# A change to a kernel

A Trainium2 kernel in raw Bass. Each change is traced through the code before it is run; then its result is given, and at the end why.

## The inputs

From the reference program:

~~~python
D_MODEL = 1024
BATCH = 1
SEQ = 2048
DEPTH = 1
CHUNK = 64
Q_BLOCK = 128
EPS = 1e-6
N_HEADS_A = 8
N_KV_A = 2
HEAD_DIM = 64
ROT_DIM = HEAD_DIM // 4
ROPE_THETA = 500000.0
N_IDX_HEADS = 8
IDX_DIM = 32
IDX_ROT_DIM = IDX_DIM // 4
TOPK_MAX = 256
WIDTH_A = N_HEADS_A * HEAD_DIM
POOL_WINDOWS = (2, 4, 8, 16)
N_POOL_GROUPS = 4
POOL_GROUP_DIM = 128
WIDTH_B = N_POOL_GROUPS * POOL_GROUP_DIM
N_BRANCHES = 2
SPLIT_SIZES = (
    WIDTH_A,
    N_KV_A * HEAD_DIM,
    N_KV_A * HEAD_DIM,
    N_IDX_HEADS * IDX_DIM,
    IDX_DIM,
    N_IDX_HEADS,
    WIDTH_A,
    WIDTH_B,
    WIDTH_B,
    N_BRANCHES * D_MODEL,
)
D_IN = int(sum(SPLIT_SIZES))
SPLIT_POINTS = [int(s) for s in np.cumsum(SPLIT_SIZES)[:-1]]
N_Q_HEADS = 8
N_KV_HEADS = 2
GQ = N_Q_HEADS // N_KV_HEADS
WINDOW = 128
BLOCK = 128
ROPE_THETA_2 = 10000.0
D_A = N_Q_HEADS * HEAD_DIM
D_KV = N_KV_HEADS * HEAD_DIM
CHUNK_2 = 128
N_GROUPS = 4
D_B = D_MODEL // 2
GROUP_W = D_B // N_GROUPS
NEG = -1e30
def setup_inputs(seed=0):
    out = dict(first_inputs(seed))
    for name, value in second_inputs(seed + 1).items():
        if name != "x":
            out[name + "_2"] = value
    return out
def setup_inputs(seed=0):
    import zlib
    import numpy as np
    out = dict(_drawn_inputs(seed))
    spreads = {}
    factors = {'norm_g': 5.422,
     'merge_bias': 8.0,
     'q_norm_g': 8.0,
     'k_norm_g': 8.0,
     'g_post_2': 33.744,
     'sinks_2': 200.0,
     'ln_v_g_2': 64.0,
     'ln_v_b_2': 200.0,
     'b_ada_2': 8.0,
     'g_pre_2': 8.0,
     'b_s_2': 33.89,
     'w_proj_a_2': 6.49}
    for name, (base, spread) in spreads.items():
        noise = np.random.default_rng([zlib.crc32(name.encode()), seed]).standard_normal(out[name].shape)
        drawn = base * np.exp(spread * noise) if base else spread * noise
        out[name] = __import__('jax').numpy.asarray(drawn.astype(out[name].dtype))
    for name, factor in factors.items():
        out[name] = (out[name] * factor).astype(out[name].dtype)
    return out
~~~

## The kernel

This version passes the check below. Parts that the changes do not touch are left out, as marked.

~~~python
from contextlib import ExitStack
import numpy as np
import concourse.bass as bass
from concourse import mybir
ALU = mybir.AluOpType
ACT = mybir.ActivationFunctionType
F32 = mybir.dt.float32
F32R = mybir.dt.float32r
BF16 = mybir.dt.bfloat16
F16 = mybir.dt.float16
I32 = mybir.dt.int32
U32 = mybir.dt.uint32
AX = mybir.AxisListType.X
DS = bass.ds
P = 128
SEQ = 2048
D = 1024
T = SEQ // P
KD = D // P
BANK = 512
# ... lines 21 to 36 left out
Q2, K2, V2, ZA2, UB2, VB2, ZB2, GA2 = 0, 512, 640, 768, 1280, 1792, 2304, 2816
# ... lines 38 to 43 left out
    for theta, half in FREQS:
        out.append(np.float32(theta) ** (-np.arange(half, dtype=np.float32) / np.float32(half)))
    return [float(v) for v in np.concatenate(out)]
class Counter:
    def __init__(self, eng, sem, base=0):
        self.eng, self.sem, self.base, self.n = eng, sem, base, 0
    def __call__(self, ins):
        ins.then_inc(self.sem, 1)
        self.n += 1
        self.eng.wait_ge(self.sem, self.base + self.n)
def f32(ap):
    return ap.bitcast(F32)
# ... lines 56 to 62 left out
def constants(c, sb, sem):
# ... lines 64 to 91 left out
    def rows_waited(eng):
        eng.wait_ge(rows_loaded, 16 * 7)
# ... lines 94 to 117 left out
    def angles(dve):
# ... lines 119 to 137 left out
        nc.vector.sem_inc(ang_ready, 1)
# ... lines 139 to 156 left out
def modulation(c, sb, ps, sem):
# ... lines 158 to 167 left out
    col = ps("col", [P, BANK])
    gate = ps("gate", [P, 2, BANK])
    c_loaded, w_loaded, w_free = sem("c_loaded"), [sem("wada_even"), sem("wada_odd")], sem("wada_free")
# ... lines 171 to 178 left out
    def load_chunk(sp, n):
        if n >= 2:
            sp.wait_ge(w_free, n - 1)
        sp.dma_start(wada[:, n % 2, :, :], c.w_ada_2[0, :, n * BANK:(n + 1) * BANK].rearrange("(k p) n -> p k n", p=P)
                     ).then_inc(w_loaded[n % 2], 16)
# ... lines 184 to 189 left out
    def product(pe, n):
        if n == 0:
            pe.wait_ge(c_ready, 1)
        pe.wait_ge(w_loaded[n % 2], 16 * (n // 2 + 1))
        if n < 4:
            for j in range(4):
                for k in range(KD):
                    last = nc.tensor.matmul(col[:, 4 * n + j:4 * n + j + 1], wada[:, n % 2, k, j * P:(j + 1) * P],
# ... lines 198 to 203 left out
    def combine(dve):
        step = Counter(dve, ada_chain)
        dve.wait_ge(w_free, CHUNKS_ADA)
        step(nc.vector.tensor_tensor(bada[:], bada[:], col[:, 0:2 * KD], ALU.add))
        nc.vector.tensor_copy(c.ada_b[:], bada[:, 0:KD])
        nc.vector.scalar_tensor_tensor(out=c.ada_a[:], in0=bada[:, KD:2 * KD], scalar=1.0, in1=gpre[:], op0=ALU.add, op1=ALU.mult)
# ... lines 210 to 216 stand in the diff
        for offset, stage in stages:
            t = u - offset
            if 0 <= t < T:
                stage(t, t % 2, t // 2)
    for u in range(first):
        step(u)
        if u == 1 and weights:
            weights()
        if u == 2 and later:
            later()
    if eng is not None:
        with eng.Fori(0, turns) as i:
            for u in (first, first + 1):
                for offset, stage in stages:
                    t = u - offset
                    stage(i * 2 + t, t % 2, i + t // 2)
    else:
        for u in range(first, first + 2 * turns):
# ... lines 235 to 240 stand in the diff
    sb, ps, sem = c.alloc(stack, "t2" if second else "t1")
    x_dram = c.x1 if second else c.x
    w_dram = c.w_in_2 if second else c.w_in
    hT_dram = c.hT
# ... lines 245 to 248 left out
        half = HD // 2
    else:
        pieces = [(0, 0, 3 * THIRD)]
        banks = [(b * THIRD, b * BANK, THIRD) for b in range(3)]
# ... lines 253 to 258 stand in the diff
    w_lo = sb("w_lo", [P, KD, width], F32R)
    x_in = sb("x_in", [P, 2, D], F32)
    xs = sb("xs", [P, 2, D], F32)
# ... lines 262 to 265 left out
    hT = sb("hT_slot", [P, 2, 2, KD, P], F32R)
# ... lines 267 to 296 left out
    w_loaded = [sem(f"w_loaded{k}") for k in range(KD)]
    w_hi_done, w_lo_done = sem("w_hi"), sem("w_lo")
    setup, setup_dve, setup_pe = sem("setup"), sem("setup_dve"), sem("setup_pe")
    x_loaded = [sem("x_even"), sem("x_odd")]
    h_stored, out_stored = [sem("hs_even"), sem("hs_odd")], [sem("os_even"), sem("os_odd")]
    v_stored = [sem("vs_even"), sem("vs_odd")]
    names = ["ss_done", "ms_done", "rms_done", "xs_done", "xT_done", "h_done", "hi_done", "lo_done", "proj_done", "pj_done",
             "msh_done", "qn_done", "pack_hi", "lo_dve", "lo_pool", "turned_a", "turned_b", "out_act_a", "out_dve_a",
             "out_dve_b"]
    names += ["mean_done", "var_done", "vr_done", "vn_done", "vnhi_done"] if second else \
        ["sq_done", "ssh_done", "rh_done", "out_act_b"]
    s = {n: sem(n) for n in names}
# ... lines 309 to 314 stand in the diff
        eng.wait_ge(s[name], t + 1 + SEED - depth)
    def cos(t, lo, n, heads):
        return spread(c.cos[:].rearrange("p t f -> p (t f)")[:, DS(t * NF + lo, n)], 1, heads)
    def sin(t, lo, n, heads):
        return spread(c.sin[:].rearrange("p t f -> p (t f)")[:, DS(t * NF + lo, n)], 1, heads)
    def rotate(step, x, tmp, t, lo, n, heads):
        a, b = x[:, :, 0:n], x[:, :, n:2 * n]
        cs, sn = cos(t, lo, n, heads), sin(t, lo, n, heads)
# ... lines 323 to 326 left out
        nc.vector.tensor_tensor(a, tmp[:, 0], tmp[:, 1], ALU.subtract)
# ... lines 328 to 332 left out
    with nc.Block() as block:
        @block.sync
        def _(sp):
# ... lines 336 to 350 left out
            for k in range(KD):
                for src, dst, n in pieces:
                    sp.dma_start(w_raw[:, k, dst:dst + n],
                                 w_dram[0, k * P:(k + 1) * P, src:src + n]).then_inc(w_loaded[k], 16)
# ... lines 355 to 363 left out
            def store_h(t, slot, used):
                sp.wait_ge(s["lo_done"], t + 1 + SEED)
                sp.dma_start(hT_dram[:, :, :, DS(t * P, P)].rearrange("j k p t -> p j k t"),
                             f32(hT[:, slot])).then_inc(h_stored[slot], 16)
            def store_v(t, slot, used):
# ... lines 369 to 376 left out
            def store_turned(t, slot, used):
# ... lines 378 to 388 left out
                else:
                    sp.dma_start(c.kiT[:, DS(row, P)], f32(kiT[:, slot])).then_inc(out_stored[slot], 16)
# ... lines 391 to 398 stand in the diff
                sp.wait_ge(h_stored[slot], 16 * T // 2)
                sp.wait_ge(v_stored[slot], 16 * T // 2)
                sp.wait_ge(out_stored[slot], 16 * STORES * T // 2)
        @block.gpsimd
        def _(pool):
            for name in names:
                nc.gpsimd.sem_inc(s[name], SEED)
# ... lines 406 to 445 left out
            def pack_low(t, slot, used):
# ... lines 447 to 450 left out
                for g in range(NKV):
                    last = nc.gpsimd.tensor_tensor(k_pack[:, g, 1], spread(qn[:, slot, NH + g, :], 1, 2), f32(k_pack[:, g, 0]),
                                                   ALU.subtract)
                last.then_inc(s["lo_pool"], 1)
            if second:
                pipeline(pool, [(SCALE, inverse_norm), (H, h_low), (PACK, pack_low), (HEADS, head_norms)], setup_masks)
            else:
                pipeline(pool, [(SCALE, inverse_norm), (HEADS, head_norms), (H, h_low), (PACK, pack_low)], setup_masks)
        @block.scalar
        def _(act):
            def split_weights():
                for k in range(KD):
                    act.wait_ge(w_loaded[k], 16 * len(pieces))
                    nc.scalar.activation(w_hi[:, k, :], w_raw[:, k, :], ACT.Copy).then_inc(w_hi_done, 1)
            def setup_high():
                if second:
                    act.wait_ge(setup_pe, 1)
# ... lines 468 to 473 stand in the diff
                reuse(act, "xT_done", t, 2)
                nc.scalar.activation(xs[:, slot, :], x_in[:, slot, :], ACT.Square, scale=D ** -0.5, accum_out=ss[:, slot:slot + 1]
                                     ).then_inc(s["ss_done"], 1)
            def h_high(t, slot, used):
                done(act, "h_done", t)
                reuse(act, "proj_done", t, 2)
                if not (isinstance(used, int) and used == 0):
                    act.wait_ge(h_stored[slot], used * 16)
                nc.scalar.activation(hT[:, slot, 0], h32[:], ACT.Copy).then_inc(s["hi_done"], 1)
            def projected(t, slot, used):
                done(act, "proj_done", t)
# ... lines 485 to 495 left out
            def head_squares(t, slot, used):
# ... lines 497 to 507 left out
            def pack_high(t, slot, used):
# ... lines 509 to 520 left out
                if not second:
                    qi = pj[:, slot, QI1:KI1].rearrange("p (h w) -> p h w", h=IH)
                    nc.scalar.activation(qi_pack[:, :, :, 0, :], spread(qi, 2, 2), ACT.Copy)
                    last = nc.scalar.activation(ki_pack[:, 0], spread(pj[:, slot, KI1:WI1], 1, 2), ACT.Copy)
                last.then_inc(s["pack_hi"], 1)
            def spatial_high(t, slot, used):
                done(act, "vn_done", t)
                reuse(act, "turned_b", t, 1)
                nc.scalar.activation(vn[:, 0], gv[:], ACT.Copy).then_inc(s["vnhi_done"], 1)
            def turned_q(t, slot, used):
                done(act, "turned_a", t)
                if not (isinstance(used, int) and used == 0):
                    act.wait_ge(out_stored[slot], used * 16 * STORES)
                nc.scalar.activation(qT[:, slot], pk_ps[:, 0:NH, :], ACT.Copy).then_inc(s["out_act_a"], 1)
            def turned_qi(t, slot, used):
                done(act, "turned_b", t)
# ... lines 537 to 543 stand in the diff
        @block.vector
        def _(dve):
            if not second:
                frequencies(dve)
            def split_weights():
                for k in range(KD):
                    dve.wait_ge(w_hi_done, k + 1)
                    nc.vector.tensor_tensor(w_lo[:, k, :], w_raw[:, k, :], f32(w_hi[:, k, :]),
                                            ALU.subtract).then_inc(w_lo_done, 1)
            def setup_low():
                if second:
                    dve.wait_ge(setup_pe, 2)
                    nc.vector.tensor_tensor(wsT[:, 1], pk_ps[:, 0:4, :], f32(wsT[:, 0]), ALU.subtract).then_inc(setup_pe, 1)
# ... lines 557 to 562 stand in the diff
                reuse(dve, "xT_done", t, 2)
                nc.vector.tensor_scalar(xs[:, slot, :], x_in[:, slot, :], rms[:, slot:slot + 1], None, ALU.mult
                                        ).then_inc(s["xs_done"], 1)
            def h(t, slot, used):
                step = Counter(dve, chain_h, t * N_H)
                done(dve, "xT_done", t)
                reuse(dve, "lo_done", t, 1)
                if second:
                    step(nc.vector.tensor_tensor(h32[:], xT_ps[:], spread(c.ada_a[:], 2, P), ALU.mult))
                    nc.vector.tensor_tensor(h32[:], h32[:], spread(c.ada_b[:], 2, P), ALU.add
                                            ).then_inc(s["h_done"], 1)
                else:
                    if isinstance(t, int) and t == 0:
                        wait_gcol(dve)
                    nc.vector.tensor_tensor(h32[:], xT_ps[:], spread(c.gcol[:], 2, P), ALU.mult
                                            ).then_inc(s["h_done"], 1)
# ... lines 579 to 582 left out
            def heads(t, slot, used):
# ... lines 584 to 604 left out
                else:
# ... lines 606 to 617 left out
                    nc.vector.sem_inc(s["qn_done"], 1)
# ... lines 619 to 626 left out
            def pack_low(t, slot, used):
# ... lines 628 to 630 left out
                if second:
                    nc.vector.tensor_tensor(q_pack[:, :, 1, :], qs[:, 0:NH, :], f32(q_pack[:, :, 0, :]), ALU.subtract)
                    done(dve, "vnhi_done", t)
                    nc.vector.tensor_tensor(vn[:, 1], gv[:], f32(vn[:, 0]), ALU.subtract).then_inc(s["lo_dve"], 1)
                else:
                    nc.vector.tensor_tensor(q_pack[:, :, 1, :], qs[:, 0:NH, :], f32(q_pack[:, :, 0, :]), ALU.subtract)
                    qi3 = pj[:, slot, QI1:KI1].rearrange("p (h w) -> p h w", h=IH)
                    nc.vector.tensor_tensor(qi_pack[:, :, :, 1, :], spread(qi3, 2, 2), f32(qi_pack[:, :, :, 0, :]),
                                            ALU.subtract)
                    nc.vector.tensor_tensor(ki_pack[:, 1], spread(pj[:, slot, KI1:WI1], 1, 2), f32(ki_pack[:, 0]),
                                            ALU.subtract).then_inc(s["lo_dve"], 1)
            def turned_k(t, slot, used):
                done(dve, "turned_a", t)
# ... lines 644 to 646 left out
            def turned_rest(t, slot, used):
                done(dve, "turned_b", t)
                if second:
                    nc.vector.tensor_tensor(svT[:, slot], pk_ps[:, 0:4, :], bs_row[:], ALU.add
                                            ).then_inc(s["out_dve_b"], 1)
                else:
# ... lines 653 to 659 stand in the diff
        @block.tensor
        def _(pe):
            def turn_spatial():
# ... lines 663 to 666 left out
            def turn_x(t, slot, used):
                if not second and isinstance(t, int) and t == 0:
                    wait_ident(pe)
                done(pe, "xs_done", t)
                reuse(pe, "h_done", t, 1)
# ... lines 672 to 674 left out
            def products(t, slot, some):
                for w0, p0, n in some:
                    for k in range(KD):
                        if isinstance(t, int) and t == 0 and w0 == 0:
                            pe.wait_ge(w_lo_done, k + 1)
                        hi, lo = hT[:, slot, 0, k, :], hT[:, slot, 1, k, :]
                        o, wh, wl = pj_ps[:, p0:p0 + n], w_hi[:, k, w0:w0 + n], w_lo[:, k, w0:w0 + n]
                        nc.tensor.matmul(o, hi, wh, start=(k == 0), stop=False)
                        nc.tensor.matmul(o, hi, wl, start=False, stop=False)
                        last = nc.tensor.matmul(o, lo, wh, start=False, stop=(k == KD - 1))
                return last
            def project_first(t, slot, used):
# ... lines 687 to 689 left out
            def project_rest(t, slot, used):
                products(t, slot, banks[1:]).then_inc(s["proj_done"], 1)
                if second and isinstance(t, int) and t == 0:
                    turn_spatial()
            def turn_heads(t, slot, used):
# ... lines 695 to 708 left out
            def turn_rest(t, slot, used):
                done(pe, "out_act_a", t)
                done(pe, "out_dve_a", t)
                if second:
                    for g in range(4):
                        hi, lo = vn[:, 0, g * P:(g + 1) * P], vn[:, 1, g * P:(g + 1) * P]
                        nc.tensor.matmul(pk_ps[:, g, :], hi, wsT[:, 0, g, :], start=True, stop=False)
                        nc.tensor.matmul(pk_ps[:, g, :], hi, wsT[:, 1, g, :], start=False, stop=False)
                        last = nc.tensor.matmul(pk_ps[:, g, :], lo, wsT[:, 0, g, :], start=False, stop=True)
                else:
                    for h in range(IH):
# ... lines 720 to 726 stand in the diff
GATES = 2 * D // P
CHUNKS = STRAIGHT + GATES
BATCHES = [((15, 11, 5), (13, 9, 7, 3)), ((14, 10, 4), (12, 8, 6, 2))]
NB = 7
NACT = 3
KEYS = 1024
def phase_first(c, stack):
    nc = c.nc
    sb, ps, sem = c.alloc(stack, "p1")
    w_dram = c.w_in
    KINDS = [("z", k) for k in (0, 1, 2, 3, 8, 9, 10, 11)] + [("u", k) for k in range(4, 8)] + [("g", k) for k in range(GATES)]
    LEAD = 3
    PLACES = [(p, 0) for p in range(LEAD)] + [(p, 1) for p in range(LEAD)] + \
        [(p, g) for p in range(LEAD, CHUNKS - LEAD) for g in range(UNITS)] + \
# ... lines 741 to 743 left out
    SLOTS_W, NPR, NO = 3, 4, 4
    TRIES = 32
    TRY_OF = [30 - j for j in range(31)]
    def unit_of(n):
        half, at = divmod(n, N_HALF)
        place, g = PLACES[at]
# ... lines 750 to 753 left out
    def last_unit(m):
        return (m // CHUNKS) * N_HALF + max(a for a, (p, _) in enumerate(PLACES) if p == m % CHUNKS)
# ... lines 756 to 761 left out
    HEADS = [[(b, i, k0, min(KEYS, (i + 1) * P - k0), h) for b, i in enumerate(tiles) for k0 in range(0, (i + 1) * P, KEYS)
              for h in range(IH)] for tiles in TILES]
    N_HEADS = len(HEADS[0])
    IDX_UNITS = [(0, 15), (52, 72)]
    TRY_UNITS = [(15, 52), (72, 106)]
# ... lines 767 to 772 left out
    def slices(half, x):
        lo, hi = IDX_UNITS[half]
        return max(0, (hi - lo) * KD * (x + 1 - FROM[half]) // (N_HEADS - FROM[half]))
    def beside_head(half, x, lag):
        lo, hi = IDX_UNITS[half]
        return [n for n in range(lo, hi) if slices(half, x - lag - 1) < (n - lo + 1) * KD <= slices(half, x - lag)]
    def beside_try(half, j):
        lo, hi = TRY_UNITS[half]
# ... lines 781 to 786 left out
    hT = sb("hT", [P, 2, KD, HALF], F32R)
    w_raw = sb("w_raw", [P, 2, KD, P], F32)
    w_hi = sb("w_hi", [P, SLOTS_W, KD, P], F32R)
    w_lo = sb("w_lo", [P, SLOTS_W, KD, P], F32R)
# ... lines 791 to 811 left out
    pr = [ps(f"pr{n}", [P, BANK]) for n in range(NPR)]
    sc_ps = [ps(f"sc_ps{n}", [P, KEYS]) for n in range(2)]
    h_loaded = [[sem(f"h_loaded{g}{k}") for k in range(KD)] for g in range(UNITS)]
    w_loaded = [sem("w_even"), sem("w_odd")]
    w_hi_done, w_lo_done = sem("w_hi_done"), [sem(f"w_lo_done{n}") for n in range(SLOTS_W)]
    unit_done, evac_done, mul_done = sem("unit_done"), sem("evac_done"), sem("mul_done")
# ... lines 818 to 823 left out
    def wait_freed(eng, n):
        if unit_of(n)[3] == "z":
            eng.wait_ge(mul_done, zs(n + 1))
        else:
            eng.wait_ge(evac_done, n + 1)
    def wait_split(eng, m):
        eng.wait_ge(w_lo_done[m % SLOTS_W], m // SLOTS_W + 1)
    with nc.Block() as block:
        @block.sync
        def _(sp):
            def load_w(m):
                if m >= 2:
                    wait_split(sp, m - 2)
                kind, k = KINDS[m % CHUNKS]
                col = (GA1 if kind == "g" else ZA1) + k * P
                sp.dma_start(w_raw[:, m % 2], w_dram[0, :, col:col + P].rearrange("(k p) n -> p k n", p=P)
                             ).then_inc(w_loaded[m % 2], 16)
            def load_h(half, g):
                if half:
                    sp.wait_ge(unit_done, half * N_HALF - (0 if g else LEAD))
                t0 = half * HALF + g * BANK
                for k in range(KD):
                    sp.dma_start(f32(hT[:, :, k, g * BANK:(g + 1) * BANK]),
                                 c.hT[:, k, :, t0:t0 + BANK].rearrange("j p t -> p j t")).then_inc(h_loaded[g][k], 16)
# ... lines 848 to 914 left out
        def _(pool):
# ... lines 916 to 918 left out
            for m in range(2 * CHUNKS):
                if not in_index(m):
                    pool.wait_ge(w_hi_done, m + 1)
# ... lines 922 to 927 left out
                    last.then_inc(w_lo_done[m % SLOTS_W], 1)
        @block.scalar
        def _(act):
            def split(m):
                act.wait_ge(w_loaded[m % 2], 16 * (m // 2 + 1))
                if m >= SLOTS_W:
                    act.wait_ge(unit_done, last_unit(m - SLOTS_W) + 1)
                nc.scalar.activation(w_hi[:, m % SLOTS_W], w_raw[:, m % 2], ACT.Copy).then_inc(w_hi_done, 1)
            def unit(n):
# ... lines 937 to 939 left out
                act.wait_ge(unit_done, n + 1)
                if n >= NO:
                    act.wait_ge(stored[n % NO], 16 * (n // NO))
                if kind == "u":
                    nc.scalar.activation(o_sb[:, n % NO], pr[n % NPR][:], ACT.Copy).then_inc(evac_done, 1)
                elif kind == "z":
                    nc.scalar.activation(o_sb[:, n % NO], pr[n % NPR][:], ACT.Sigmoid).then_inc(evac_done, 1)
# ... lines 947 to 996 left out
        def _(dve):
            def low_part(m):
                dve.wait_ge(w_hi_done, m + 1)
                nc.vector.tensor_tensor(w_lo[:, m % SLOTS_W], w_raw[:, m % 2], f32(w_hi[:, m % SLOTS_W]), ALU.subtract
                                        ).then_inc(w_lo_done[m % SLOTS_W], 1)
            def unit(n):
# ... lines 1003 to 1005 left out
                if unit_of(n)[3] == "z":
                    dve.wait_ge(evac_done, n + 1)
                    nc.vector.tensor_tensor(o_sb[:, n % NO], pr[n % NPR][:], o_sb[:, n % NO], ALU.mult).then_inc(mul_done, 1)
# ... lines 1009 to 1028 left out
            def begin(half, step):
# ... lines 1030 to 1033 left out
                nc.vector.sem_inc(cand_ready, 1)
# ... lines 1035 to 1108 left out
        def _(pe):
            def products(n, k):
                half, place, g, _, _ = unit_of(n)
                m = half * CHUNKS + place
                if k == 0:
                    if n == first_unit(m):
                        wait_split(pe, m)
                    if n >= NPR:
                        wait_freed(pe, n - NPR)
                if place == 0:
                    pe.wait_ge(h_loaded[g][k], 16 * (half + 1))
                hi, lo = hT[:, 0, k, g * BANK:(g + 1) * BANK], hT[:, 1, k, g * BANK:(g + 1) * BANK]
                wh, wl = w_hi[:, m % SLOTS_W, k, :], w_lo[:, m % SLOTS_W, k, :]
                nc.tensor.matmul(pr[n % NPR][:], wh, hi, start=(k == 0), stop=False)
                nc.tensor.matmul(pr[n % NPR][:], wh, lo, start=False, stop=False)
                last = nc.tensor.matmul(pr[n % NPR][:], wl, hi, start=False, stop=(k == KD - 1))
                if k == KD - 1:
                    last.then_inc(unit_done, 1)
# ... lines 1127 to 1151 left out
def phase_attention(c, stack):
    nc = c.nc
    sb, ps, sem = c.alloc(stack, "a1")
# ... lines 1155 to 1157 left out
    BATCHED = 8
# ... lines 1159 to 1177 left out
    scored, read, maxed, negated, exped = sem("scored"), sem("read"), sem("maxed"), sem("negated"), sem("exped")
# ... lines 1179 to 1182 left out
    TURNS = [(i, g) for i in range(T) for g in range(NKV)]
# ... lines 1184 to 1187 left out
    KEYS = [sum(i + 1 for i, _ in TURNS[:turn]) for turn in range(N_TURNS + 1)]
# ... lines 1189 to 1194 left out
    def packed():
        out, b, col = [], 0, 0
        for i, _ in TURNS:
            n = (i + 1) * P
            if col + n > SEQ:
                b, col = b + 1, 0
# ... lines 1201 to 1203 left out
    BINS = packed()
# ... lines 1205 to 1208 left out
    def place(turn, r):
        b, col = BINS[turn]
# ... lines 1211 to 1213 left out
    def feeding():
# ... lines 1215 to 1217 left out
        done = 0
        for turn, (i, _) in enumerate(TURNS):
# ... lines 1220 to 1222 left out
            for x, (r, m) in enumerate(items):
# ... lines 1224 to 1227 left out
                done = step
# ... lines 1229 to 1243 left out
    with nc.Block() as block:
# ... lines 1245 to 1299 left out
        def _(dve):
# ... lines 1301 to 1327 left out
            def invert(turn, r):
# ... lines 1329 to 1334 left out
                lo = st - r if turn < BATCHED else st
# ... lines 1336 to 1376 left out
        def _(pe):
# ... lines 1378 to 1391 left out
            def turn_keys(n):
# ... lines 1393 to 1397 left out
                for r in range(REP):
                    at, col = place(turn, r)
# ... lines 1400 to 1420 left out
def phase_pool(c, stack):
    nc = c.nc
    sb, ps, sem = c.alloc(stack, "pl")
    G = len(WINDOWS)
# ... lines 1425 to 1430 left out
    w_raw = sb("w_raw", [P, G, P], F32)
    w_hi = sb("w_hi", [P, G, P], F32R)
    w_lo = sb("w_lo", [P, G, P], F32R)
# ... lines 1434 to 1436 left out
    u_loaded, z_loaded, w_loaded = [sem("u_even"), sem("u_odd")], [sem("z_even"), sem("z_odd")], sem("w_loaded")
    halo, w_hi_done, w_lo_done = sem("halo"), sem("w_hi_done"), sem("w_lo_done")
# ... lines 1439 to 1441 left out
    with nc.Block() as block:
# ... lines 1443 to 1481 left out
        def _(dve):
            step = Counter(dve, chain)
            def pool_group(g):
# ... lines 1485 to 1487 left out
                while span < w:
                    lo = 2 * span - 1
# ... lines 1490 to 1516 left out
        def _(pe):
            pe.wait_ge(w_lo_done, 1)
# ... lines 1519 to 1532 left out
def phase_output(c, stack, second):
    nc = c.nc
    sb, ps, sem = c.alloc(stack, "o2" if second else "o1")
# ... lines 1536 to 1542 left out
    NO = 4
    tag = "r2" if second else "r1"
    yT = sb("yT", [P, T, KD, P], F32)
    w_hi = sb("w_hi", [P, KD, D], F32R)
    with ExitStack() as shared:
        w_raw = c.alloc(shared, tag)[0]("w_raw", [P, KD, D], F32)
    w_lo = sb("w_lo", [P, KD, D], F32R)
# ... lines 1550 to 1562 left out
    w_loaded, w_hi_done, w_lo_done = [sem(f"w_loaded{n}") for n in range(KD)], sem("w_hi_done"), sem("w_lo_done")
# ... lines 1564 to 1578 left out
    def wait_low(eng, x):
        if x in ON_DVE:
            eng.wait_ge(lo_done[0], ON_DVE.index(x) + 1)
        else:
            eng.wait_ge(lo_done[1], x + 1 - sum(y in ON_DVE for y in range(x)))
# ... lines 1584 to 1587 left out
    with nc.Block() as block:
        @block.sync
        def _(sp):
# ... lines 1591 to 1597 left out
            def load_weights(n):
                for half, w in enumerate((wa, wb)):
                    sp.dma_start(part(w_raw, n)[:, half * KB:(half + 1) * KB],
                                 w[0, :, n * P:(n + 1) * P].rearrange("(k p) n -> p k n", p=P)).then_inc(w_loaded[n], 16)
# ... lines 1602 to 1638 left out
            sp.wait_ge(out_done, T)
            sp.dma_start(out_dram[(T - 1) * P:, :], x_out[:, (T - 1) % 2]).then_inc(stored[(T - 1) % 2], 16)
            for s in (0, 1):
                sp.wait_ge(stored[s], 16 * T // 2)
        @block.gpsimd
        def _(pool):
            def low(t):
                pool.wait_ge(y_hi_done, t + 1)
                nc.gpsimd.tensor_tensor(y_lo[:, t % 2], tile(t), f32(y_hi[:, t % 2]), ALU.subtract).then_inc(y_lo_done, 1)
# ... lines 1648 to 1668 left out
        def _(act):
            def high(t):
# ... lines 1671 to 1675 left out
                nc.scalar.activation(y_hi[:, t % 2], tile(t), ACT.Copy).then_inc(y_hi_done, 1)
            def high_weights(n):
                act.wait_ge(w_loaded[n], 32)
                nc.scalar.activation(part(w_hi, n), part(w_raw, n), ACT.Copy).then_inc(w_hi_done, 1)
            high_weights(0)
            for x in range(GROUPS * KD):
# ... lines 1682 to 1692 left out
                nc.scalar.activation(in_hi[:, x % RING], raw(x), ACT.Copy).then_inc(hi_done, 1)
            high(0)
            high(1)
            for k in range(KD):
                act.wait_ge(wo_loaded[k], 16)
                nc.scalar.activation(part(w_hi, k), part(w_raw, k), ACT.Copy).then_inc(wo_hi_done, 1)
# ... lines 1699 to 1710 left out
        def _(dve):
# ... lines 1712 to 1715 left out
            def low_merge(n):
                dve.wait_ge(w_hi_done, n + 1)
                nc.vector.tensor_tensor(part(w_lo, n), part(w_raw, n), f32(part(w_hi, n)), ALU.subtract).then_inc(w_lo_done, 1)
            low_merge(0)
            for x in ON_DVE:
                dve.wait_ge(hi_done, x + 1)
                nc.vector.tensor_tensor(in_lo[:, x], raw(x), f32(in_hi[:, x]), ALU.subtract).then_inc(lo_done[0], 1)
# ... lines 1723 to 1753 left out
        def _(pe):
            def branch(u, half):
                tg, dc = divmod(u, KD)
                cols = slice(dc * P, (dc + 1) * P)
                if half == 0:
                    if tg == 0:
                        pe.wait_ge(w_lo_done, dc + 1)
# ... lines 1761 to 1797 left out
def phase_second(c, stack):
    nc = c.nc
    sb, ps, sem = c.alloc(stack, "p2")
    w_dram = c.w_in_2
    KINDS = [("z", k) for k in range(4)] + [x for k in range(4) for x in (("u", k), ("b", k))] + \
        [("g", k) for k in range(GATES)]
    COLUMN = {"z": ZA2, "u": UB2, "b": ZB2, "g": GA2}
    LEAD = 3
    PLACES = [(p, 0) for p in range(LEAD)] + [(p, 1) for p in range(LEAD)] + \
        [(p, g) for p in range(LEAD, CHUNKS - LEAD) for g in range(UNITS)] + \
        [(p, 0) for p in range(CHUNKS - LEAD, CHUNKS)] + [(p, 1) for p in range(CHUNKS - LEAD, CHUNKS)]
    N_HALF = len(PLACES)
    N_UNITS = 2 * N_HALF
    SLOTS_W, NPR, NO = 3, 3, 4
    def unit_of(n):
        half, at = divmod(n, N_HALF)
        place, g = PLACES[at]
        kind, k = KINDS[place]
        return half, place, g, kind, k
    def first_unit(m):
        return (m // CHUNKS) * N_HALF + min(a for a, (p, _) in enumerate(PLACES) if p == m % CHUNKS)
    def last_unit(m):
# ... lines 1820 to 1827 stand in the diff
    N = len(TURNS)
    HALF_TURNS = N // 2
    SCALE = HD ** -0.5
# ... lines 1831 to 1834 left out
        return sum(len(key_tiles(i)) for i, _ in TURNS[:turn])
    def turn_at(n, first):
        half, at = divmod(n, N_HALF)
# ... lines 1838 to 1847 stand in the diff
    qT = sb("qT", [P, 2, NH, P], F32R)
    kT = sb("kT", [P, 2, 2 * NKV, WIN], F32R)
    v = sb("v", [P, 2, 2, 2, NKV, P], F32R)
# ... lines 1851 to 1856 left out
    total = sb("total", [P, 2, REP], F32)
    inv = sb("inv", [P, 2, REP], F32)
    pt = sb("pt", [P, NT, 2, REP * P], F32R)
# ... lines 1860 to 1865 stand in the diff
    h_loaded = [[sem(f"h_loaded{g}{k}") for k in range(KD)] for g in range(UNITS)]
    w_loaded = [sem("w_even"), sem("w_odd")]
    w_hi_done, w_lo_done = sem("w_hi_done"), sem("w_lo_done")
    unit_done, evac_done, mul_done, b_done, u_done = (sem("unit_done"), sem("evac_done"), sem("mul_done"), sem("b_done"),
# ... lines 1870 to 1874 left out
    scored, read, peaked, negated, exped = sem("scored"), sem("read"), sem("peaked"), sem("negated"), sem("exped")
    summed, inv_done, normed = sem("summed"), sem("inv_done"), sem("normed")
    turned, hi_done, lo_done, weighed, gated = sem("turned"), sem("hi_done"), sem("lo_done"), sem("weighed"), sem("gated")
    def wait_freed(eng, n):
        if unit_of(n)[3] in "zb":
            eng.wait_ge(mul_done, count(n + 1, "zb"))
        else:
            eng.wait_ge(evac_done, n + 1)
    def out_slot(n):
        return count(n, "zbg") % NO, count(n, "zbg") // NO
    with nc.Block() as block:
        @block.sync
        def _(sp):
            def load_w(m):
                if m >= 2:
                    sp.wait_ge(w_lo_done, m - 1)
                kind, k = KINDS[m % CHUNKS]
                col = COLUMN[kind] + k * P
                sp.dma_start(w_raw[:, m % 2], w_dram[0, :, col:col + P].rearrange("(k p) n -> p k n", p=P)
                             ).then_inc(w_loaded[m % 2], 16)
            def load_h(half, g):
                if half:
# ... lines 1897 to 1903 stand in the diff
                if i >= 2:
                    sp.wait_ge(weighed, keys_before(2 * (i - 1)))
                sp.dma_start(f32(qT[:, s]).rearrange("p h t -> p (h t)"), c.qT[i]).then_inc(tile_loaded[s], 16)
                sp.dma_start(f32(kT[:, s, :, lo * P:]), c.kT[:, :, (i - 1 + lo) * P:(i + 1) * P].rearrange("j p t -> p j t")
                             ).then_inc(tile_loaded[s], 16)
                sp.dma_start(f32(v[:, s, lo:]).rearrange("p t j g w -> p t (j g w)"),
                             c.v[i - 1 + lo:i + 1].rearrange("t p n -> p t n")).then_inc(tile_loaded[s], 16)
# ... lines 1911 to 1943 left out
            def store_a(turn):
                i, g = TURNS[turn]
# ... lines 1946 to 1958 stand in the diff
                    if 4 <= m + 2 < 2 * CHUNKS:
                        load_w(m + 2)
# ... lines 1961 to 1964 left out
                if n == N_HALF - LEAD:
                    load_h(1, 0)
                if n == N_HALF:
                    load_h(1, 1)
# ... lines 1969 to 1972 left out
                if turn is not None and turn % 2 == 0 and 2 <= turn // 2 + 1 < T:
# ... lines 1974 to 1983 left out
                sp.wait_ge(stored[slot], 16 * len([n for n in range(N_UNITS) if unit_of(n)[3] != "u" and out_slot(n)[0] == slot]))
            for s in (0, 1):
# ... lines 1986 to 1991 stand in the diff
                                        ).then_inc(w_lo_done, 1)
            def normalise(turn):
                s, lo = turn % 2, 0 if TURNS[turn][0] else P
                pool.wait_ge(inv_done, turn + 1)
                nc.gpsimd.tensor_tensor(prob[:, s, :, lo:], prob[:, s, :, lo:], spread(inv[:, s], 2, WIN - lo), ALU.mult
                                        ).then_inc(normed, 1)
            for n in range(N_UNITS):
                for m in split_at(n):
                    split(m)
                turn = turn_at(n, SCORES_AT)
                if turn is not None:
# ... lines 2003 to 2008 stand in the diff
                    act.wait_ge(unit_done, last_unit(m - SLOTS_W) + 1)
                nc.scalar.activation(w_hi[:, m % SLOTS_W], w_raw[:, m % 2], ACT.Copy).then_inc(w_hi_done, 1)
            def unit(n):
                _, _, g, kind, _ = unit_of(n)
                act.wait_ge(unit_done, n + 1)
                if kind == "u":
                    if count(n, "u") >= UNITS:
                        act.wait_ge(b_done, count(n, "u") - 1)
                    nc.scalar.activation(ug[:, g], pr[n % NPR][:], ACT.Gelu).then_inc(evac_done, 1)
                else:
# ... lines 2019 to 2021 left out
                    nc.scalar.activation(o_sb[:, slot], pr[n % NPR][:], ACT.Sigmoid).then_inc(evac_done, 1)
            def exponentials(turn):
                s, lo = turn % 2, 0 if TURNS[turn][0] else P
# ... lines 2025 to 2048 left out
        def _(dve):
            def scores(turn):
                i, g = TURNS[turn]
                s, lo = turn % 2, 0 if i else P
# ... lines 2053 to 2073 left out
            def low_parts(turn):
                for j in range(len(key_tiles(TURNS[turn][0]))):
                    n = keys_before(turn) + j
                    dve.wait_ge(hi_done, n + 1)
                    nc.vector.tensor_tensor(pt[:, n % NT, 1], t_ps[n % 2][:].rearrange("p h t -> p (h t)"), f32(pt[:, n % NT, 0]),
                                            ALU.subtract).then_inc(lo_done, 1)
# ... lines 2080 to 2088 left out
            def unit(n):
# ... lines 2090 to 2095 left out
                elif kind in "zb":
                    slot, _ = out_slot(n)
                    dve.wait_ge(evac_done, n + 1)
                    nc.vector.tensor_tensor(o_sb[:, slot], pr[n % NPR][:], o_sb[:, slot], ALU.mult).then_inc(mul_done, 1)
# ... lines 2100 to 2103 left out
            for n in range(N_UNITS):
# ... lines 2105 to 2111 left out
                turn = turn_at(n, WEIGH_AT)
                if turn is not None:
                    finish(turn)
# ... lines 2115 to 2120 stand in the diff
                if n == first_unit(m):
                    pe.wait_ge(w_lo_done, m + 1)
# ... lines 2123 to 2131 stand in the diff
                    last = nc.tensor.matmul(pr[n % NPR][:], wl, hi, start=False, stop=(k == KD - 1))
                last.then_inc(unit_done, 1)
            def scores(turn):
                i, g = TURNS[turn]
                s, lo = i % 2, 0 if i else P
# ... lines 2137 to 2140 left out
                for r in range(REP):
                    for part in (0, 1):
                        last = nc.tensor.matmul(s_ps[:, r, lo:], qT[:, s, g * REP + r, :], kT[:, s, 2 * g + part, lo:],
                                                start=(part == 0), stop=(part == 1))
                last.then_inc(scored, 1)
            def turn_keys(turn):
                i, g = TURNS[turn]
                pe.wait_ge(normed, turn + 1)
                for j, kt in enumerate(key_tiles(i)):
# ... lines 2150 to 2152 left out
                    for r in range(REP):
                        col = (kt - i + 1) * P
# ... lines 2155 to 2169 left out
            for n in range(N_UNITS):
# ... lines 2171 to 2173 left out
                turn = turn_at(n, WEIGH_AT)
                if turn is not None:
                    weigh(turn)
# ... lines 2177 to 2183 stand in the diff
    c.nc, c.out = nc, out
    (c.x, c.positions, c.norm_g, c.w_in, c.merge_bias, c.q_norm_g, c.k_norm_g, c.pool_w, c.pool_scale,
     c.w_branch_a, c.w_branch_b, c.w_out, c.c_2, c.positions_2, c.w_ada_2, c.b_ada_2, c.g_pre_2, c.g_post_2,
     c.w_in_2, c.sinks_2, c.ln_v_g_2, c.ln_v_b_2, c.w_s_2, c.b_s_2, c.w_proj_a_2, c.w_proj_b_2, c.w_out_2) = ins
    def alloc(stack, prefix):
        def sb(name, shape, dt):
            return stack.enter_context(nc.sbuf_tensor(f"{prefix}_{name}", shape, dt))
        def ps(name, shape):
            return stack.enter_context(nc.psum_tensor(f"{prefix}_{name}", shape, F32))
        def sem(name):
            return nc.alloc_semaphore(f"{prefix}_{name}")
        return sb, ps, sem
    c.alloc = alloc
# ... lines 2197 to 2199 left out
    c.hT = dram("s_hT", [2, KD, P, SEQ])
# ... lines 2201 to 2215 left out
        sb, _, _ = alloc(keep, "keep")
# ... lines 2217 to 2263 left out
~~~

## The check

Each version is built for the chip and then run in the instruction-level simulator with its race detector on. The run must end, and the outputs must be finite and agree with the reference within bounds. A version can fail by a data race, a semaphore race, a deadlock, NaN or inf, wrong values, a read of memory that it has not written, or a refusal by the build. The simulator fills memory that was never written with NaN and refuses most reads of bytes that still belong to an earlier tile. The race detector takes semaphore waits and drains, with what follows from them, as order. Queue order serves between TensorE's matmuls and transposes, except in the row-tile case below; on another engine it does not order a compute instruction's write after an earlier compute instruction's read, whatever the distance. It also counts as data races, when nothing orders them, two engines on one PSUM bank and 32-partition quadrant, reads included; two matmuls from different row tiles of one tiling mode into one bank and quadrant; and two Pool instructions in which different Q7 cores both read or both write the same 16 partitions, the cores being counted from each operand's start partition. A wait on an engine's compute instruction covers its earlier compute instructions. Most reads of SBUF or PSUM bytes last written under another tensor's name are refused, padding included.

## Change 1, to the kernel above

~~~diff
--- before.py
+++ after.py
@@ -210,7 +210,14 @@
         step(nc.vector.tensor_tensor(gate_b[:], gate[:].rearrange("p a b -> p (a b)"), gate_b[:], ALU.add))
         step(nc.vector.tensor_tensor(c.gpost_gate[:], g_post[:], gate_b[:], ALU.mult))
     return CHUNKS_ADA, load_rows, load_chunk, sigmoid, silu, product, combine
-def pipeline(eng, stages, weights=None, later=None):
+def handed_on(c, stack, name):
+    sb, _, _ = c.alloc(stack, name)
+    w_raw = sb("w_raw", [P, 2, KD, P], F32)
+    w_hi = sb("w_hi", [P, 3, KD, P], F32R)
+    w_lo = sb("w_lo", [P, 3, KD, P], F32R)
+    hT = [sb(f"hT{g}", [P, 2, KD, BANK], F32R) for g in range(2)]
+    return w_raw, w_hi, w_lo, hT
+def pipeline(eng, stages, weights=None, later=None, ending=None):
     first = max(offset for offset, _ in stages)
     turns = (T - first) // 2
     def step(u):
@@ -235,6 +242,8 @@
             step(u)
     for u in range(first + 2 * turns, T + first):
         step(u)
+        if ending:
+            ending(u - T)
 def phase_tokens(c, stack, second):
     SCALE, H, PROJECT, HEADS, PACK, TURN = range(6)
     nc = c.nc
@@ -253,6 +262,11 @@
         width = 3 * THIRD
         half = HD // 8
     QK = NH + NKV
+    if second:
+        with ExitStack() as shared:
+            next_raw, next_hi, next_lo, next_hT = handed_on(c, shared, "t2n")
+            c.heads = [c.alloc(shared, "t2n")[1](f"pr{n}", [P, BANK]) for n in range(2)]
+            c.handed = next_raw, next_hi, next_lo, next_hT
     w_hi = sb("w_hi", [P, KD, width], F32R)
     with ExitStack() as shared:
         w_raw = c.alloc(shared, "t2r" if second else "t1r")[0]("w_raw", [P, KD, width], F32)
@@ -309,6 +323,8 @@
     chain_h, chain_n, chain_v = sem("chain_h"), sem("chain_n"), sem("chain_v")
     SEED = 2
     STORES = 3 if second else 4
+    next_loaded, next_h_loaded = [sem(f"next_loaded{m}") for m in range(3)], [[sem(f"next_h{g}{k}") for k in range(KD)] for g in range(2)]
+    next_hi_done, next_lo_done, next_done = sem("next_hi_done"), sem("next_lo_done"), sem("next_done")
     def done(eng, name, t):
         eng.wait_ge(s[name], t + 1 + SEED)
     def reuse(eng, name, t, depth):
@@ -391,8 +407,32 @@
                     sp.wait_ge(s["out_act_b"], now)
                     sp.dma_start(c.qiT[DS(tile, 1)].rearrange("o p n -> (o p) n"),
                                  f32(qiT[:, slot]).rearrange("p h t -> p (h t)")).then_inc(out_stored[slot], 16)
+            def load_next(m):
+                if m == 2:
+                    sp.wait_ge(next_lo_done, 1)
+                col = ZA2 + m * P
+                sp.dma_start(next_raw[:, m % 2], w_dram[0, :, col:col + P].rearrange("(k p) n -> p k n", p=P)
+                             ).then_inc(next_loaded[m], 16)
+            def load_next_h(g):
+                for k in range(KD):
+                    sp.dma_start(f32(next_hT[g][:, :, k]), hT_dram[:, k, :, g * BANK:(g + 1) * BANK].rearrange("j p t -> p j t")
+                                 ).then_inc(next_h_loaded[g][k], 16)
+            def ahead(turn):
+                if turn == H + 1:
+                    done(sp, "proj_done", T - 1)
+                    for slot in (0, 1):
+                        sp.wait_ge(h_stored[slot], 16 * T // 2)
+                    load_next(0)
+                    load_next(1)
+                    load_next_h(0)
+                    load_next(2)
+                    load_next_h(1)
             pipeline(None, [(SCALE - 1, next_x), (TURN, store_turned), (H, store_h),
-                            (PACK, store_v)])
+                            (PACK, store_v)], ending=ahead if second else None)
+            if second:
+                for g in range(2):
+                    for k in range(KD):
+                        sp.wait_ge(next_h_loaded[g][k], 16)
             if not second:
                 rows_waited(sp)
             for slot in (0, 1):
@@ -468,6 +508,10 @@
                     nc.scalar.activation(wsT[:, 0], pk_ps[:, 0:4, :], ACT.Copy).then_inc(setup_pe, 1)
                 else:
                     sines(act)
+            def next_high(turn):
+                for m in {PROJECT: (0, 1), TURN - 1: (2,)}.get(turn, ()):
+                    act.wait_ge(next_loaded[m], 16)
+                    nc.scalar.activation(next_hi[:, m], next_raw[:, m % 2], ACT.Copy).then_inc(next_hi_done, 1)
             def squares(t, slot, used):
                 act.wait_ge(x_loaded[slot], used * 16 + 16)
                 reuse(act, "ms_done", t, 2)
@@ -537,7 +581,7 @@
                 nc.scalar.activation(qiT[:, slot], pk_ps[:, 0:IH, :], ACT.Copy).then_inc(s["out_act_b"], 1)
             if second:
                 pipeline(act, [(TURN, turned_q), (SCALE, squares), (H, h_high), (PACK, spatial_high), (PACK, pack_high),
-                               (HEADS, head_squares), (PROJECT, projected)], split_weights, setup_high)
+                               (HEADS, head_squares), (PROJECT, projected)], split_weights, setup_high, next_high)
             else:
                 pipeline(act, [(TURN, turned_q), (HEADS, head_squares), (SCALE, squares), (H, h_high), (TURN, turned_qi),
                                (PACK, pack_high), (PROJECT, projected)], split_weights, setup_high)
@@ -557,6 +601,11 @@
                 else:
                     angles(dve)
                     rows(dve)
+            def next_low(turn):
+                for m in {PROJECT: (0, 1), TURN - 1: (2,)}.get(turn, ()):
+                    dve.wait_ge(next_hi_done, m + 1)
+                    nc.vector.tensor_tensor(next_lo[:, m], next_raw[:, m % 2], f32(next_hi[:, m]), ALU.subtract
+                                            ).then_inc(next_lo_done, 1)
             N_H, N_N, N_V = (1, 3, 1) if second else (0, 6, 0)
             def scaled(t, slot, used):
                 done(dve, "rms_done", t)
@@ -653,7 +702,7 @@
                     nc.vector.tensor_copy(kiT[:, slot], pk_ps[:, IH, :]).then_inc(s["out_dve_b"], 1)
             if second:
                 pipeline(dve, [(TURN, turned_k), (PACK, spatial), (H, h), (SCALE, scaled), (TURN, turned_rest), (PACK, pack_low),
-                               (HEADS, heads)], split_weights, setup_low)
+                               (HEADS, heads)], split_weights, setup_low, next_low)
             else:
                 pipeline(dve, [(TURN, turned_k), (HEADS, sums), (H, h), (SCALE, scaled), (HEADS, heads), (TURN, turned_rest),
                                (PACK, pack_low)], split_weights, setup_low)
@@ -720,7 +769,22 @@
                         nc.tensor.transpose(pk_ps[:, h, :], f32(qi_pack[:, h]).rearrange("p d j w -> p (d j w)"), c.ident[:])
                     last = nc.tensor.transpose(pk_ps[:, IH, :], f32(ki_pack[:]).rearrange("p j d w -> p (j d w)"), c.ident[:])
                 last.then_inc(s["turned_b"], 1)
-            pipeline(pe, [(TURN, turn_heads), (H, turn_x), (PROJECT, project_first), (TURN, turn_rest), (PROJECT, project_rest)])
+            def next_unit(turn):
+                m = turn - (TURN - 2)
+                if m not in (0, 1):
+                    return
+                pe.wait_ge(next_lo_done, m + 1)
+                done(pe, "h_done", T - 1)
+                for k in range(KD):
+                    if m == 0:
+                        pe.wait_ge(next_h_loaded[0][k], 16)
+                    hi, lo = next_hT[0][:, 0, k], next_hT[0][:, 1, k]
+                    nc.tensor.matmul(c.heads[m][:], next_hi[:, m, k], hi, start=(k == 0), stop=False)
+                    nc.tensor.matmul(c.heads[m][:], next_hi[:, m, k], lo, start=False, stop=False)
+                    last = nc.tensor.matmul(c.heads[m][:], next_lo[:, m, k], hi, start=False, stop=(k == KD - 1))
+                last.then_inc(next_done, 1)
+            pipeline(pe, [(TURN, turn_heads), (H, turn_x), (PROJECT, project_first), (TURN, turn_rest), (PROJECT, project_rest)],
+                     ending=next_unit if second else None)
 HALF = SEQ // 2
 UNITS = HALF // BANK
 STRAIGHT = 12
@@ -1820,8 +1884,9 @@
         return (m // CHUNKS) * N_HALF + max(a for a, (p, _) in enumerate(PLACES) if p == m % CHUNKS)
     def count(n, kinds):
         return sum(unit_of(u)[3] in kinds for u in range(n))
+    READY = 2
     def split_at(n):
-        return [m for m in range(2 * CHUNKS) if n == (0 if m < SLOTS_W else last_unit(m - SLOTS_W) + 1)]
+        return [m for m in range(SLOTS_W, 2 * CHUNKS) if n == last_unit(m - SLOTS_W) + 1]
     PAIRS = REP // 2
     WIN = 2 * P
     TURNS = [(i, g) for i in range(T) for g in range(NKV)]
@@ -1838,10 +1903,8 @@
         r, rest = divmod(at - first, 3)
         return half * HALF_TURNS + r if rest == 0 and 0 <= r < HALF_TURNS else None
     SCORES_AT, KEYS_AT, WEIGH_AT = 6, 9, 10
-    hT = sb("hT", [P, 2, KD, HALF], F32R)
-    w_raw = sb("w_raw", [P, 2, KD, P], F32)
-    w_hi = sb("w_hi", [P, SLOTS_W, KD, P], F32R)
-    w_lo = sb("w_lo", [P, SLOTS_W, KD, P], F32R)
+    handed_on(c, stack, "p2n")
+    w_raw, w_hi, w_lo, hT = c.handed
     o_sb = sb("o_sb", [P, NO, BANK], F32)
     ug = sb("ug", [P, UNITS, BANK], F32)
     sv = sb("sv", [P, 2, BANK], F32)
@@ -1860,6 +1923,7 @@
     z = sb("z", [P, 2, PAIRS, P], F32)
     aT = sb("aT", [P, 2, PAIRS, P], F32)
     pr = [ps(f"pr{n}", [P, BANK]) for n in range(NPR)]
+    pr[0:READY] = c.heads
     s_ps = ps("s_ps", [P, REP, WIN])
     t_ps = [ps(f"t_ps{n}", [P, REP, P]) for n in range(2)]
     o_ps = ps("o_ps", [P, REP * P])
@@ -1897,7 +1961,7 @@
                     sp.wait_ge(unit_done, half * N_HALF - (0 if g else LEAD))
                 t0 = half * HALF + g * BANK
                 for k in range(KD):
-                    sp.dma_start(f32(hT[:, :, k, g * BANK:(g + 1) * BANK]),
+                    sp.dma_start(f32(hT[g][:, :, k]),
                                  c.hT[:, k, :, t0:t0 + BANK].rearrange("j p t -> p j t")).then_inc(h_loaded[g][k], 16)
             def load_tile(i):
                 s, lo = i % 2, 0 if i else 1
@@ -1946,13 +2010,9 @@
                 sp.wait_ge(gated, 2 * (turn + 1))
                 sp.dma_start(c.aT[2 * g:2 * g + 2, :, i * P:(i + 1) * P].rearrange("c p t -> p c t"), aT[:, turn % 2]
                              ).then_inc(a_stored[turn % 2], 16)
-            load_w(0)
-            load_w(1)
-            load_h(0, 0)
-            load_w(2)
             load_tile(0)
-            load_h(0, 1)
             load_w(3)
+            load_w(4)
             load_tile(1)
             for n in range(N_UNITS):
                 for m in split_at(n):
@@ -1986,6 +2046,9 @@
                 sp.wait_ge(a_stored[s], 16 * T)
         @block.gpsimd
         def _(pool):
+            nc.gpsimd.sem_inc(w_lo_done, SLOTS_W)
+            nc.gpsimd.sem_inc(w_loaded[0], 32)
+            nc.gpsimd.sem_inc(w_loaded[1], 16)
             def split(m):
                 pool.wait_ge(w_hi_done, m + 1)
                 nc.gpsimd.tensor_tensor(w_lo[:, m % SLOTS_W], w_raw[:, m % 2], f32(w_hi[:, m % SLOTS_W]), ALU.subtract
@@ -2003,6 +2066,7 @@
                     normalise(turn)
         @block.scalar
         def _(act):
+            nc.scalar.sem_inc(w_hi_done, SLOTS_W)
             def split(m):
                 act.wait_ge(w_loaded[m % 2], 16 * (m // 2 + 1))
                 if m >= SLOTS_W:
@@ -2115,6 +2179,7 @@
                 unit(n)
         @block.tensor
         def _(pe):
+            nc.tensor.sem_inc(unit_done, READY)
             def products(n):
                 half, place, g, _, _ = unit_of(n)
                 m = half * CHUNKS + place
@@ -2123,9 +2188,9 @@
                 if n >= NPR:
                     wait_freed(pe, n - NPR)
                 for k in range(KD):
-                    if place == 0:
-                        pe.wait_ge(h_loaded[g][k], 16 * (half + 1))
-                    hi, lo = hT[:, 0, k, g * BANK:(g + 1) * BANK], hT[:, 1, k, g * BANK:(g + 1) * BANK]
+                    if place == 0 and half:
+                        pe.wait_ge(h_loaded[g][k], 16)
+                    hi, lo = hT[g][:, 0, k], hT[g][:, 1, k]
                     wh, wl = w_hi[:, m % SLOTS_W, k, :], w_lo[:, m % SLOTS_W, k, :]
                     nc.tensor.matmul(pr[n % NPR][:], wh, hi, start=(k == 0), stop=False)
                     nc.tensor.matmul(pr[n % NPR][:], wh, lo, start=False, stop=False)
@@ -2177,7 +2242,8 @@
                 turn = turn_at(n, SCORES_AT)
                 if turn is not None:
                     scores(turn)
-                products(n)
+                if n >= READY:
+                    products(n)
 PHASES = ["tok1", "proj1", "att1", "pool", "out1", "tok2", "second", "out2"]
 def build_program(nc, ins, out):
     c = Ctx()
~~~

### Trace

1. The diff, hunk by hunk.
- `handed_on` reserves w_raw, w_hi, w_lo, hT0 and hT1. `pipeline` gains `ending(u - T)`.
- tok2 overlays those tensors and two PSUM tensors `t2n_pr0/1` on its own storage, and keeps the handles in `c`.
- New semaphores: next_loaded x3, next_h 2x8, next_hi_done, next_lo_done, next_done.
- SP gets `ahead`, plus final waits on next_h.
- ACT `next_high`, DVE `next_low` and PE `next_unit` prepare three weight chunks and two units.
- phase_second: `split_at` starts at 3, `p2n` is a placeholder, `pr[0:2]` is replaced, hT is split by g, the early loads are removed, four semaphores are seeded, and products start at n=2.

2. Bytes. next_raw is 2*8*128*4 = 8 KiB, next_hi and next_lo are 12 KiB each, and each hT is 2*8*512*4 = 32 KiB. That is 96 KiB: raw 0-8, hi 8-20, lo 20-32, hT0 32-64, hT1 64-96. The line giving tok2's width is left out. The projected columns Q2 to ZA2 (768) plus VB2 to ZB2 (512) suggest 1280, so w_hi would be 40 KiB, w_lo (on w_raw's place) 40, x_in 8 and xs 8. The sum is also 96 KiB, ending with xs. phase_second's total is unchanged, since the old hT was 64 KiB too.

3. Can a load overwrite tok2's live data? The static tail is u = 15..20, so turn = -1..4. SP's `ahead` fires at turn 2 (u=18) and first does `done(sp, "proj_done", T - 1)`. That increment is on the last projection matmul of t=15, so w_hi and w_lo have been read. The matmuls follow h_done(15), xT_done(15), xs_done(15), rms_done(15) and the squares, so x_in and xs are finished as well. An unseen use of xs as scratch cannot be judged. On the printed lines the overlay is ordered.

4. Does the early h load see stored data? SP waits for both `h_stored` at 128. Eight stores per slot at 16 each make exactly 128, the last issued at u=16. A DMA semaphore at its full count means that the data has landed, as the Trainium skill's DMA page says. Tokens 0..1023 are covered.

5. Could the tail deadlock? SP at u=18 needs PE's u=17 work. That needs only stores from earlier steps, and store_turned(13) stands before `ahead`. SP issues chunks 0 and 1 and hT0; `load_next(2)` waits next_lo_done >= 1. ACT at turn 2 converts m=0,1 after next_loaded[m] >= 16, and DVE at turn 2 follows. Neither needs SP's u=19. Chunk 2 is handled at turn 4. PE takes m=0 at turn 3 and m=1 at turn 4, needing next_lo_done 1 and 2. Every wait has an earlier producer.

6. Is raw slot 0 reused safely? Chunk 2 overwrites it after next_lo_done >= 1. DVE low 0 itself waited for next_hi_done >= 1, so both readers have finished. ACT's write to next_hi and DVE's to next_lo inherit the proj_done order through next_loaded.

7. PSUM. `t2n_pr0/1` take the first two free banks of tok2. The tok2 PSUM allocations are left out. xT_ps holds 8*128 fp32, two banks, and `done(pe, "h_done", T - 1)` covers its last DVE read. PE's own earlier writes are in queue order. The placement is unseen, but the wait fits that tensor. Both units write [P,512], one bank each, with `start` at k=0.

8. Are the prepared values the right ones? KINDS[0..2] are z 0,1,2, hence ZA2 + m*P, as in `load_next`. Units 0 and 1 are (place 0, g 0) and (place 1, g 0). `next_unit` uses weight m and next_hT[0], with the same three products in the same order. The values match.

9. Who owns the bytes in phase_second? Reads go through `c.handed` and `c.heads`, the same names that wrote them; `p2n` and the replaced p2 pr tensors are never written. Addresses agree if both phases begin at the same base; no earlier sb call is printed in either. Use after leaving the stack has the form of tok2's w_raw, whose handle stays valid.

10. Completion across the phases. DVE's chunk 2 result and PE's unit 1 have no wait inside tok2, and `sem_inc(unit_done, READY)` is not itself a completion signal. Order must come from the phase boundary. The boundary lines are left out; it already has to order all SBUF reuse between phases. DMAs get explicit waits: ACT waits for all three next_loaded, SP for all sixteen next_h.

11. phase_second counts. load_w(3) needs w_lo_done >= 2 and load_w(4) needs >= 3; the seed is 3. ACT split(3) needs w_loaded[1] >= 32 = 16 seed + 16 DMA; split(4) needs w_loaded[0] >= 48 = 32 + 16. split_at(4) = [3] because last_unit(0) is 3, and there SP issues load_w(5), so no chunk is lost or loaded twice. Pool waits w_hi_done >= 4 = seed 3 + 1. PE n=2 waits w_lo_done >= 3 and brings unit_done to 3; n=3 waits for unit 0 to be freed. Half 1 waits h_loaded >= 16, its first load. Middle trips keep m+1 and n+1, and the last unit ends at N_UNITS.

12. Could a wait on w_loaded be met wrongly? Pool seeds w_lo_done before w_loaded, so SP's DMA for chunk 3 may increment w_loaded[1] before the seed arrives. The wait at 32 still needs both, because chunk 5's DMA waits for w_lo_done >= 4, which follows split 3. Likewise 48 on w_loaded[0] cannot be filled by chunk 6. The skill's DMA page asks for a dedicated semaphore that is 0 at first DMA use, so the seed departs from that advice. The arithmetic stays exact, yet a strict detector could object; this is the main remaining risk.

13. New operands: ACT and DVE work in SBUF, matmuls read SBUF and write one bank, DMAs go from DRAM to SBUF; all are legal. The 22 new semaphores are taken in both token phases; the recycling lines are left out, so that total cannot be formed.

14. Forecast: no fault is established by the printed lines. The riskiest new access is the load of hT1 over tok2's w_lo, x_in and xs, closed by `done(sp, "proj_done", T - 1)`. Residual doubt lies with the seeded DMA semaphores and the unseen allocation order. A pass is expected.

Verdict before the run: it passes the check (chance of passing: 70 in 100).

### Result

The version passed the check. It also gave the right result on a Trainium2 chip.

## Why change 1 passed

A near version read memory that it had not written, or went out of bounds:

~~~text
RuntimeError: Attempt to read data for sbuf tensor p2n_w_hi (id: 157) accessed memory that's potentially conflicting with
  - t2n_w_hi (line 2252, 
~~~

From that version to this one:

~~~diff
--- before.py
+++ after.py
@@ -267,4 +267,5 @@
             next_raw, next_hi, next_lo, next_hT = handed_on(c, shared, "t2n")
             c.heads = [c.alloc(shared, "t2n")[1](f"pr{n}", [P, BANK]) for n in range(2)]
+            c.handed = next_raw, next_hi, next_lo, next_hT
     w_hi = sb("w_hi", [P, KD, width], F32R)
     with ExitStack() as shared:
@@ -1903,5 +1904,6 @@
         return half * HALF_TURNS + r if rest == 0 and 0 <= r < HALF_TURNS else None
     SCORES_AT, KEYS_AT, WEIGH_AT = 6, 9, 10
-    w_raw, w_hi, w_lo, hT = handed_on(c, stack, "p2n")
+    handed_on(c, stack, "p2n")
+    w_raw, w_hi, w_lo, hT = c.handed
     o_sb = sb("o_sb", [P, NO, BANK], F32)
     ug = sb("ug", [P, UNITS, BANK], F32)
@@ -1922,4 +1924,5 @@
     aT = sb("aT", [P, 2, PAIRS, P], F32)
     pr = [ps(f"pr{n}", [P, BANK]) for n in range(NPR)]
+    pr[0:READY] = c.heads
     s_ps = ps("s_ps", [P, REP, WIN])
     t_ps = [ps(f"t_ps{n}", [P, REP, P]) for n in range(2)]
@@ -2010,4 +2013,5 @@
             load_tile(0)
             load_w(3)
+            load_w(4)
             load_tile(1)
             for n in range(N_UNITS):
~~~

The easiest place to break was the change of owner. In tok2, the `handed_on(c, shared, "t2n")` tensors are written by DMA, ScalarE and VectorE. The second phase then reads the same bytes: `products(2)` multiplies `w_hi` slot 2, prepared by `next_high`. A new allocation at the same addresses is not enough, because the checker ties written bytes to the tensor's name.

The near version used `w_raw, w_hi, w_lo, hT = handed_on(c, stack, "p2n")`. Its message says a read for `p2n_w_hi` touched memory conflicting with `t2n_w_hi`. Here `handed_on(c, stack, "p2n")` only reserves the space, and `w_raw, w_hi, w_lo, hT = c.handed` reads under the writing name. The deciding rule is the check's own: most reads of SBUF or PSUM bytes last written under another tensor's name are refused. `pr[0:READY] = c.heads` applies the same rule to the two finished PSUM units; its absence alone was not run.

The overlay is also ordered. `done(sp, "proj_done", T - 1)` stands before the first early load, so the weights and activations of tok2 have been consumed. Both `h_stored` waits at 128 cover the DRAM read.

The near version also lacked `load_w(4)`. With `split_at` starting at 3, the loop's next load is chunk 5, so chunk 4 would never load. That fault alone was not run.

The trace in hindsight. The forecast was right. Step 9 decided it: reads go through `c.handed` and `c.heads`, the names that wrote. One count is false: step 1 says that four semaphores are seeded, but the diff seeds five, namely `w_lo_done`, `w_loaded[0]`, `w_loaded[1]`, `w_hi_done` and `unit_done`; the forecast did not rest on it. Step 11's counts hold: seeds 3, 32 and 16, waits 32 and 48, and `load_w(5)` at n=4. Steps 2, 3, 7, 9 and 10 rested partly on left-out lines: tok2's width, possible scratch use of `xs`, PSUM placement, the phases' base addresses and the phase boundary. Step 12's doubt about seeding DMA semaphores is settled for this checker by the pass, and the chip run also gave the right result. The semaphore total left open in step 13 fitted.

To carry over. When one phase prepares buffers that a later phase reads at the same addresses, check that the later reads go through the handle that wrote the bytes, with the new allocation serving only to reserve them. Check too that each load removed from the prologue is issued exactly once elsewhere.
